# A change to a kernel

A Trainium2 kernel in Tile. Each change is traced through the code before it is run; then its result is given, and at the end why.

## The inputs

From the reference program:

~~~python
D_MODEL = 1024
BATCH = 1
SEQ = 512
DEPTH = 2
HEAD_DIM = 64
N_SLOTS = D_MODEL // HEAD_DIM
SB_HEADS = N_SLOTS // 2
SB_WIDTH = SB_HEADS * HEAD_DIM
DIFF_HEADS = N_SLOTS // 4
DIFF_VDIM = 2 * HEAD_DIM
DIFF_WIDTH = DIFF_HEADS * DIFF_VDIM
DIFF_QK_WIDTH = DIFF_HEADS * 2 * HEAD_DIM
EVEN_IN = 3 * SB_WIDTH + 2 * DIFF_QK_WIDTH + DIFF_WIDTH
DIL_HEADS = N_SLOTS
ODD_IN = 3 * DIL_HEADS * HEAD_DIM
DIL_BRANCHES = ((128, 1), (512, 4), (2048, 16))
W_MAX = 2048
Q_BLOCK = 128
NUM_BUCKETS = 32
MAX_DISTANCE = 128
D_FF = 4 * D_MODEL
PLE_DIM = 256
N_EVEN = (DEPTH + 1) // 2
N_ODD = DEPTH // 2
NORM_EPS = 1e-6
SUBLN_EPS = 1e-5
NEG = -1e30
kernel_name = "hybrid_stickbreak_diff_dilated_trunk"
_drawn_inputs = setup_inputs
def setup_inputs(seed: int = 0) -> dict:
    key = jax.random.key(seed)
    ks = jax.random.split(key, 24)
    nrm = jax.random.normal
    f32 = jnp.float32
    D = D_MODEL
    return {
        "x": nrm(ks[0], (BATCH, SEQ, D), f32),
        "p": nrm(ks[1], (DEPTH, BATCH, SEQ, PLE_DIM), f32),
        "t5_table": 0.5 * nrm(ks[2], (NUM_BUCKETS, N_SLOTS), f32),
        "w_in_even": nrm(ks[3], (N_EVEN, D, EVEN_IN), f32) * D ** -0.5,
        "w_out_even": nrm(ks[4], (N_EVEN, SB_WIDTH + DIFF_WIDTH, D), f32) * (SB_WIDTH + DIFF_WIDTH) ** -0.5,
        "lambda_q1": 0.1 * nrm(ks[5], (N_EVEN, HEAD_DIM), f32),
        "lambda_k1": 0.1 * nrm(ks[6], (N_EVEN, HEAD_DIM), f32),
        "lambda_q2": 0.1 * nrm(ks[7], (N_EVEN, HEAD_DIM), f32),
        "lambda_k2": 0.1 * nrm(ks[8], (N_EVEN, HEAD_DIM), f32),
        "subln_g": 1.0 + 0.02 * nrm(ks[9], (N_EVEN, DIFF_VDIM), f32),
        "w_in_odd": nrm(ks[10], (N_ODD, D, ODD_IN), f32) * D ** -0.5,
        "w_out_odd": nrm(ks[11], (N_ODD, DIL_HEADS * HEAD_DIM, D), f32) * (DIL_HEADS * HEAD_DIM) ** -0.5,
        "norm_mix_g": 1.0 + 0.02 * nrm(ks[12], (DEPTH, D), f32),
        "norm_mlp_g": 1.0 + 0.02 * nrm(ks[13], (DEPTH, D), f32),
        "w_mlp_up": nrm(ks[14], (DEPTH, D, D_FF), f32) * D ** -0.5,
        "w_mlp_down": nrm(ks[15], (DEPTH, D_FF, D), f32) * D_FF ** -0.5,
        "norm_ple_g": 1.0 + 0.02 * nrm(ks[16], (DEPTH, D), f32),
        "w_ple_gate": nrm(ks[17], (DEPTH, D, D), f32) * D ** -0.5,
        "w_ple_proj": nrm(ks[18], (DEPTH, PLE_DIM, D), f32) * PLE_DIM ** -0.5,
        "final_norm_g": 1.0 + 0.02 * nrm(ks[19], (D,), f32),
    }
def setup_inputs(seed=0):
    import zlib
    import numpy as np
    out = dict(_drawn_inputs(seed))
    spreads = {}
    factors = {'lambda_q1': 8.0,
     'lambda_k2': 2.956,
     'subln_g': 5.209,
     'norm_mix_g': 2.82,
     'norm_mlp_g': 2.744,
     'norm_ple_g': 8.0,
     'final_norm_g': 2.841}
    for name, (base, spread) in spreads.items():
        noise = np.random.default_rng([zlib.crc32(name.encode()), seed]).standard_normal(out[name].shape)
        drawn = base * np.exp(spread * noise) if base else spread * noise
        out[name] = __import__('jax').numpy.asarray(drawn.astype(out[name].dtype))
    for name, factor in factors.items():
        out[name] = (out[name] * factor).astype(out[name].dtype)
    return out
~~~

## The kernel

This version passes the check below.

~~~python
import math
from contextlib import ExitStack
import numpy as np
import concourse.bass as bass
import concourse.tile as tile
from concourse import mybir
from concourse.masks import make_identity
from concourse._compat import with_exitstack
F32 = mybir.dt.float32
F32R = mybir.dt.float32r
I32 = mybir.dt.int32
AF = mybir.ActivationFunctionType
ALU = mybir.AluOpType
AX = mybir.AxisListType
P = 128
D = 1024
S = 512
KT = D // P
QT = S // P
HD = 64
FF = 4 * D
PLE = 256
DEPTH = 2
NORM_EPS = 1e-6
SUBLN_EPS = 1e-5
LAMBDA_INIT = 0.8 - 0.6 * math.exp(-0.3 * 0)
BIG = 1e30
UL = 640
WARM = 16
PVLAG = 1
GROUPS = ((2, 3, 0, 1), (0, 1, 2, 3))
def _bucket(dist):
    n = np.maximum(dist, 0)
    nf = np.maximum(n, 1).astype(np.float32)
    large = 16 + (np.log(nf / np.float32(16)) / np.float32(math.log(8.0)) * np.float32(16)).astype(np.int32)
    return np.where(n < 16, n, np.minimum(large, 31))
def _consts():
    d = np.arange(UL) - P
    onehot = np.zeros((32, UL), np.float32)
    b = _bucket(d)
    onehot[b, np.arange(UL)] = 1.0
    offs = np.zeros((2, UL), np.float32)
    cnt = (
        ((d >= 0) & (d <= 128)).astype(np.int64)
        + ((d >= 0) & (d <= 512) & (d % 4 == 0))
        + ((d >= 0) & (d <= 2048) & (d % 16 == 0))
    )
    offs[0] = np.where(d >= 0, 0.0, BIG)
    offs[1] = np.where(cnt > 0, -np.log(np.maximum(cnt, 1)), BIG)
    return onehot, offs
@with_exitstack
def trunk(
    ctx: ExitStack,
    tc: tile.TileContext,
    xT, pT, gvec, t5_table, lambdas, w_in, w_outa, w_outb, w_up, w_down, w_gate, w_proj,
    final_norm_g, onehot, offs, out,
):
    nc = tc.nc
    uid = [0]
    def nm(s):
        uid[0] += 1
        return f"{s}_{uid[0]}"
    cpool = ctx.enter_context(tc.tile_pool(name="cpool", bufs=1))
    dpool = ctx.enter_context(tc.tile_pool(name="dpool", bufs=1, space=bass.MemoryType.DRAM))
    wpool = ctx.enter_context(tc.tile_pool(name="wpool", bufs=2))
    apool = ctx.enter_context(tc.tile_pool(name="apool", bufs=8))
    spool = ctx.enter_context(tc.tile_pool(name="spool", bufs=8))
    psum = ctx.enter_context(tc.tile_pool(name="psum", bufs=2, space=bass.MemoryType.PSUM))
    def const(shape, name, dtype=F32):
        return cpool.tile(shape, dtype, tag=name, name=name)
    T_BUFS = {"e": 4, "tmp": 1}
    def t2k(tag, pool=None, dtype=F32):
        return (pool or spool).tile([P, S], dtype, tag=tag, name=nm(tag), bufs=T_BUFS.get(tag, 2))
    def col(name="c"):
        return spool.tile([P, 1], F32, tag="col", name=nm(name), bufs=24)
    PS_BUFS = {"mm": 4, "sc": 2, "tp": 1, "pv": 1}
    def ps(tag):
        return psum.tile([P, S], F32, tag=tag, name=nm(tag), bufs=PS_BUFS[tag])
    wide = ["mm", "mm", "mm", "mm", "sc", "sc", "tp", "pv"]
    wide_i = [0]
    def ps_wide():
        t = ps(wide[wide_i[0] % 8])
        wide_i[0] += 1
        return t
    lo_eng = [nc.gpsimd]
    def wload(src):
        raw = wpool.tile([P, src.shape[-1]], F32, tag="raw", name=nm("raw"), bufs=2)
        nc.sync.dma_start(raw, src)
        return raw
    def wsplit(raw, i, nk, n, pool=None):
        bufs = 3 if pool is None else 4
        hi = (pool or wpool).tile([P, nk, n], F32R, tag="wh", name=nm("wh"), bufs=bufs)
        lo = (pool or wpool).tile([P, nk, n], F32R, tag="wl", name=nm("wl"), bufs=bufs)
        src = raw[:, i * nk * n:(i + 1) * nk * n].rearrange("p (k c) -> p k c", k=nk)
        nc.scalar.activation(hi, src, AF.Copy)
        lo_eng[0].tensor_tensor(lo, src, hi.bitcast(F32), op=ALU.subtract)
        return hi, lo
    def block(src, nk, n):
        raw = wload(src)
        return [wsplit(raw, i, nk, n) for i in range(src.shape[-1] // (nk * n))]
    def mm3(acc, lh, ll, rh, rl, start, stop):
        nc.tensor.matmul(acc, lh, rh, start=start, stop=False)
        nc.tensor.matmul(acc, lh, rl, start=False, stop=False)
        nc.tensor.matmul(acc, ll, rh, start=False, stop=stop)
    def lin(acc, wh, wl, ahl, k0, nk, start=True, stop=True):
        for k in range(nk):
            ah, al = ahl[k0 + k]
            mm3(acc, wh[:, k], wl[:, k], ah, al, start and k == 0, stop and k == nk - 1)
    def lin_units(accs, ws, ahl, k0, nk, outer):
        pairs = [(i, k) for k in range(nk) for i in range(len(accs))] if outer else \
            [(i, k) for i in range(len(accs)) for k in range(nk)]
        for i, k in pairs:
            ah, al = ahl[k0 + k]
            mm3(accs[i], ws[i][0][:, k], ws[i][1][:, k], ah, al, k == 0, k == nk - 1)
            yield 2.0
    def run(units):
        for _ in units:
            pass
    def interleave(units, total, steps):
        spent, at = 0.0, 0
        for cost in units:
            spent += cost
            while at < len(steps) and at * total < spent * len(steps):
                steps[at]()
                at += 1
        for step in steps[at:]:
            step()
    def split_tile(src, scale=None, bufs=8):
        hi = apool.tile([P, S], F32R, tag="hi", name=nm("hi"), bufs=bufs)
        lo = apool.tile([P, S], F32R, tag="lo", name=nm("lo"), bufs=bufs)
        if scale is None:
            nc.scalar.activation(hi, src, AF.Copy)
            nc.vector.tensor_tensor(lo, src, hi.bitcast(F32), op=ALU.subtract)
        else:
            nc.scalar.activation(hi, src, AF.Copy, scale=scale)
            nc.vector.scalar_tensor_tensor(lo, src, scale, hi.bitcast(F32), op0=ALU.mult, op1=ALU.subtract)
        return hi, lo
    ident = const([P, P], "ident")
    make_identity(nc, ident)
    ones_d = const([P, P], "ones_d")
    nc.vector.memset(ones_d, 1.0 / D)
    ones_r = const([P, P], "ones_r", F32R)
    nc.vector.tensor_copy(ones_r, ones_d)
    eps_n = const([P, 1], "eps_n")
    nc.vector.memset(eps_n, NORM_EPS)
    eps_s = const([P, 1], "eps_s")
    nc.vector.memset(eps_s, SUBLN_EPS)
    sbmask = const([P, P], "sbmask")
    nc.gpsimd.memset(sbmask, 0.0)
    nc.gpsimd.affine_select(
        out=sbmask, in_=sbmask, compare_op=ALU.is_gt, fill=-BIG, base=0,
        pattern=[[-1, P]], channel_multiplier=1,
    )
    def rsqrt(y, t, mean, eps, eps_t, scale=1.0, tables=None):
        ln = nc.scalar.activation(y, mean, AF.Ln, bias=eps_t, scale=scale)
        if tables is not None:
            order(ln.ins, tables)
        nc.scalar.activation(y, y, AF.Exp, scale=-0.5)
        nc.vector.tensor_tensor(t, y, y, op=ALU.mult)
        nc.vector.scalar_tensor_tensor(t, mean, eps / scale, t, op0=ALU.add, op1=ALU.mult)
        nc.vector.scalar_tensor_tensor(y, t, 3.0 / scale, y, op0=ALU.subtract, op1=ALU.mult)
    def use_tables(after):
        ins = nc.scalar.preload_act_table_set("natural_log_exp_and_others").ins
        for a in after:
            order(ins, a)
        return ins
    def order(later, earlier):
        tc.add_manual_dep(
            later, earlier.name,
            mybir.DependencyInfo(mybir.DependencyClass.NoSync, mybir.DependencyReason.DATA),
            reason="activation tables")
    class Norm:
        def __init__(self, kind, layer):
            self.kind, self.layer, self.hl, self.acc = kind, layer, {}, None
        def done(self, k, stats=True):
            self.hl[k] = split_tile(h[k], gcol(self.kind, self.layer, k))
            if stats:
                self.stats(k)
        def stats(self, k):
            if self.acc is None:
                self.acc = t2k("rstd")
                nc.scalar.activation(self.acc, h[k], AF.Square)
            else:
                sq = t2k("e")
                nc.scalar.activation(sq, h[k], AF.Square)
                nc.vector.tensor_tensor(self.acc, self.acc, sq, op=ALU.add)
        def finish(self, tables=None):
            mp = ps("tp")
            hi, lo = t2k("e", dtype=F32R), t2k("e", dtype=F32R)
            nc.scalar.activation(hi, self.acc, AF.Copy)
            nc.vector.tensor_tensor(lo, self.acc, hi.bitcast(F32), op=ALU.subtract)
            nc.tensor.matmul(mp, ones_r, hi, start=True, stop=False)
            nc.tensor.matmul(mp, ones_r, lo, start=False, stop=True)
            rsqrt(self.acc, t2k("e"), mp, NORM_EPS, eps_n, tables=tables)
            return self.acc
        def parts(self):
            return [self.hl[k] for k in range(KT)]
    def newton(y, x, t):
        nc.vector.tensor_tensor(t, y, y, op=ALU.mult)
        nc.vector.scalar_tensor_tensor(t, t, -0.5, x, op0=ALU.mult, op1=ALU.mult)
        nc.vector.scalar_tensor_tensor(y, t, 1.5, y, op0=ALU.add, op1=ALU.mult)
    def rsqrt_cols(dst, x, t):
        nc.vector.tensor_scalar(dst.bitcast(I32), x.bitcast(I32), 1, None, op0=ALU.arith_shift_right)
        nc.vector.tensor_scalar(
            dst.bitcast(I32), dst.bitcast(I32), -1, 0x5F3759DF, op0=ALU.mult, op1=ALU.add)
        for _ in range(3):
            newton(dst, x, t)
    def tok_cols(rstd):
        rp = ps("tp")
        for t in range(QT):
            nc.tensor.transpose(rp[:, t * P:(t + 1) * P], rstd[:, t * P:(t + 1) * P], ident)
        rc = spool.tile([P, QT], F32, tag="rcol", name=nm("rcol"), bufs=2)
        nc.vector.tensor_scalar(rc, rp.rearrange("p (t c) -> p t c", c=P)[:, :, 0], -0.5, None, op0=ALU.mult)
        return rc
    h = [const([P, S], f"h{k}") for k in range(KT)]
    gcols = const([P, 49], "gcols")
    gsub = const([P, 1], "gsub")
    neglam = const([P, 1], "neglam")
    def gcol(kind, layer, k):
        j = 16 * kind + 8 * layer + k
        return gcols[:, j:j + 1]
    nc.scalar.preload_act_table_set("natural_log_exp_and_others")
    warm = ps("mm")
    for _ in range(WARM):
        nc.tensor.matmul(warm[:, 0:P], ident, ident, start=True, stop=True)
    norm = Norm(0, 0)
    raw0 = wpool.tile([P, 2 * KT * P], F32, tag="raw", name=nm("raw"), bufs=2)
    nc.sync.dma_start(gcols, gvec)
    for k in range(KT):
        nc.sync.dma_start(h[k], xT[k])
        if k in (0, 1):
            half = slice(0, KT * P) if k == 0 else slice(KT * P, 2 * KT * P)
            nc.sync.dma_start(raw0[:, half], w_in[0, 0, :, half])
    blk0 = []
    for k in range(KT):
        norm.done(k, stats=False)
        if k in (0, 1):
            lo_eng[0] = nc.vector
            blk0.append(wsplit(raw0, len(blk0), KT, P))
            lo_eng[0] = nc.gpsimd
    for k in range(KT):
        norm.stats(k)
    urow = dpool.tile([2, 16, UL], F32, tag="urow", name="urow")
    def prepare():
        a, b, c, d = (t2k("e") for _ in range(4))
        lamt = t2k("tmp")[:, 0:4 * HD].rearrange("p (j c) -> p j c", j=4)
        nc.sync.dma_start(d[0:32, 384:400], t5_table)
        nc.sync.dma_start(a[0:32], onehot[:, 0:512])
        nc.sync.dma_start(d[0:32, 0:128], onehot[:, 512:640])
        for l, m in enumerate((b, c)):
            nc.sync.dma_start(m[0:16], bass.AP(tensor=offs.tensor, offset=offs.offset + l * UL, ap=[[0, 16], [1, 512]]))
        nc.sync.dma_start(
            d[0:16, 128:384].rearrange("p (l c) -> p l c", l=2),
            bass.AP(tensor=offs.tensor, offset=offs.offset + 512, ap=[[0, 16], [UL, 2], [1, 128]]))
        nc.sync.dma_start(lamt, bass.AP(tensor=lambdas.tensor, offset=lambdas.offset, ap=[[0, P], [HD, 4], [1, HD]]))
        for c0, src, offm in ((0, a[0:32], (b[0:16], c[0:16])),
                              (512, d[0:32, 0:128], (d[0:16, 128:256], d[0:16, 256:384]))):
            up = ps("sc")[0:16, 0:src.shape[-1]]
            nc.tensor.matmul(up, d[0:32, 384:400], src, start=True, stop=True)
            for l in range(2):
                nc.vector.scalar_tensor_tensor(offm[l], up, -1.0, offm[l], op0=ALU.mult, op1=ALU.add)
                nc.sync.dma_start(urow[l, :, c0:c0 + src.shape[-1]], offm[l])
        nc.vector.tensor_tensor(lamt[:, 0:2, :], lamt[:, 0:2, :], lamt[:, 2:4, :], op=ALU.mult)
        lsum = const([P, 2], "lsum")
        nc.vector.reduce_sum(lsum, lamt[:, 0:2, :], axis=AX.X)
        nc.scalar.activation(lsum, lsum, AF.Exp)
        nc.vector.tensor_tensor(neglam, lsum[:, 1:2], lsum[:, 0:1], op=ALU.subtract)
        nc.vector.tensor_scalar(neglam, neglam, -LAMBDA_INIT, None, op0=ALU.add)
        nc.vector.tensor_scalar(gsub, gcols[:, 48:49], -0.5 * (D // P) * (1.0 - LAMBDA_INIT), None, op0=ALU.mult)
    def mixer(layer, norm, nxt):
        st = ExitStack()
        mpool = st.enter_context(tc.tile_pool(name=f"mpool{layer}", bufs=2))
        NSLOT = 13
        pth = [mpool.tile([P, NSLOT, P], F32R, tag=f"pth{i}", name=nm("pth"), bufs=1) for i in range(2)]
        ptl = [mpool.tile([P, NSLOT, P], F32R, tag=f"ptl{i}", name=nm("ptl"), bufs=1) for i in range(2)]
        for t in pth + ptl:
            nc.gpsimd.memset(t[:, 11, :].bitcast(F32), 0.0)
        pt_i = [0]
        ahl = norm.parts()
        stat = {}
        def statistics():
            stat["rstd"] = norm.finish(use_tables(sig_tail) if layer else None)
            stat["rcol"] = tok_cols(stat["rstd"])
        nblk = [0]
        def next_block():
            nblk[0] += 1
            return w_in[layer, nblk[0] - 1]
        first = []
        oT = [mpool.tile([P, S], F32, tag=f"o{k}", name=nm("o"), bufs=1) for k in range(KT)]
        def project(g, cur):
            kind = "dil" if layer else ("sb" if g < 2 else "diff")
            start = not first
            first.append(g)
            v = mpool.tile([P, QT, 512], F32R, tag="v", name=nm("v"), bufs=2)
            def values():
                raw = wload(next_block())
                accs = [ps_wide() if start else ps("mm") for _ in range(QT)]
                for half in range(2):
                    wh, wl = wsplit(raw, half, 4, 256)
                    for t in range(QT):
                        for k in range(4):
                            ah, al = ahl[4 * half + k]
                            tk = slice(t * P, (t + 1) * P)
                            mm3(accs[t][:, 0:256], ah[:, tk], al[:, tk], wh[:, k], wl[:, k],
                                half == 0 and k == 0, half == 1 and k == 3)
                            yield 1.0
                        if half == 1:
                            evacuate_values(t, accs[t])
            def evacuate_values(t, acc):
                sc = stat["rcol"][:, t:t + 1]
                if kind == "diff":
                    src = acc[:, 0:256]
                    vh, vl = v[:, t, 0:256], v[:, t, 256:512]
                else:
                    src = acc[:, 0:256].rearrange("p (a c) -> p a c", a=4)
                    vv = v[:, t, :].rearrange("p (a b c) -> p a b c", a=4, b=2)
                    vh, vl = vv[:, :, 0, :], vv[:, :, 1, :]
                nc.scalar.activation(vh, src, AF.Copy, scale=sc)
                nc.vector.scalar_tensor_tensor(vl, src, sc, vh.bitcast(F32), op0=ALU.mult, op1=ALU.subtract)
            heads = []
            def queries_keys():
                qscale = -0.5 * HD ** -0.5 if kind == "sb" else 0.5 * HD ** -0.5
                qk = []
                for isq in (True, False):
                    src = next_block()
                    blk = blk0 if isq and start and not layer else block(src, KT, P)
                    accs = [ps_wide() if start else ps("mm") for _ in range(2)]
                    if start:
                        yield from lin_units(accs, blk, ahl, 0, KT, isq)
                        if isq:
                            statistics()
                        for i, acc in enumerate(accs):
                            evacuate(isq, i, acc, qk, qscale)
                    else:
                        for i, acc in enumerate(accs):
                            yield from lin_units([acc], [blk[i]], ahl, 0, KT, False)
                            evacuate(isq, i, acc, qk, qscale)
            def evacuate(isq, i, acc, qk, qscale):
                rstd = stat["rstd"]
                f = t2k("tmp")
                nc.vector.scalar_tensor_tensor(f, acc, qscale if isq else -0.5, rstd, op0=ALU.mult, op1=ALU.mult)
                lower, upper = slice(0, 64), slice(64, 128)
                if isq:
                    qq = []
                    for a, b in ((lower, upper), (upper, lower)):
                        q = mpool.tile([P, S], F32R, tag="qq", name=nm("qq"), bufs=6)
                        nc.scalar.activation(q[a], f[a], AF.Copy)
                        nc.vector.tensor_tensor(q[b], f[a], q[a].bitcast(F32), op=ALU.subtract)
                        qq.append(q)
                    qk.append(qq)
                else:
                    kl = mpool.tile([P, S], F32R, tag="kl", name=nm("kl"), bufs=3)
                    for s, (a, b) in enumerate(((lower, upper), (upper, lower))):
                        kh = mpool.tile([P, S], F32R, tag="kh", name=nm("kh"), bufs=6)
                        nc.scalar.activation(kh[a], f[a], AF.Copy)
                        nc.scalar.activation(kh[b], f[a], AF.Copy)
                        nc.vector.tensor_tensor(kl[a], f[a], kh[a].bitcast(F32), op=ALU.subtract)
                        heads.append((qk[i][s], kh, kl, a))
            cur.extend((g, kind, v, heads))
            if start:
                wide_i[0] = 0
                yield from queries_keys()
                yield from values()
            else:
                yield from values()
                yield from queries_keys()
        def scores(hd, i):
            q, kh, kl, a = hd
            n = max(256, P * (i + 1))
            sp = ps("sc")
            qs = slice(i * P, (i + 1) * P)
            nc.tensor.matmul(sp[:, 0:n], q[:, qs], kh[:, 0:n], start=True, stop=False)
            nc.tensor.matmul(sp[:, 0:n], q[a, qs], kl[a, 0:n], start=False, stop=True)
            return sp
        def load_bias(slot):
            bt = mpool.tile([P, S], F32, tag="bias", name=nm("bias"), bufs=2)
            src = bass.AP(tensor=urow.tensor, offset=urow.offset + (layer * 16 + slot) * UL + 1, ap=[[1, P], [1, S]])
            nc.sync.dma_start(bt, src)
            return bt
        def soft(hd, bt, i):
            n = P * (i + 1)
            sp = scores(hd, i)
            e = t2k("e")
            mn, s, r = col("mn"), col("s"), col("r")
            nc.vector.tensor_tensor_reduce(
                e[:, 0:n], sp[:, 0:n], bt[:, 0:n][:, ::-1], op0=ALU.add, op1=ALU.min,
                scale=1.0, scalar=3e38, accum_out=mn)
            nc.scalar.activation(e[:, 0:n], e[:, 0:n], AF.Exp, scale=-1.0, bias=mn, accum_out=s)
            nc.vector.reciprocal(r, s)
            return e, r
        def transpose_in(e, i, pt):
            n = P * (i + 1)
            tp = ps("tp")
            for j in range(i + 1):
                nc.tensor.transpose(tp[:, j * P:(j + 1) * P], e[:, j * P:(j + 1) * P], ident)
            src = tp[:, 0:n].rearrange("p (j c) -> p j c", c=P)
            dh = pth[pt][:, i:i + 3 * i + 1:3, :]
            dl = ptl[pt][:, i:i + 3 * i + 1:3, :]
            nc.scalar.activation(dh, src, AF.Copy)
            nc.vector.tensor_tensor(dl, src, dh.bitcast(F32), op=ALU.subtract)
        def pv(parts):
            op = ps("pv")
            nmm = len(parts) * QT
            c = 0
            for j in range(QT):
                s0, q0 = (11, 256) if j == 3 else (4 * j, P * j)
                for stat, pt in parts:
                    mov = pt[:, s0:3 * j + 4, :].rearrange("p a b -> p (a b)")
                    nc.tensor.matmul(op[:, q0:S], stat(j), mov, start=c == 0, stop=c == nmm - 1)
                    c += 1
            return op
        def attend(g, kind, v, heads):
            LAG = 2
            nh = 2 if kind == "diff" else 4
            pts = [(pt_i[0] + x) % 2 for x in range(nh)]
            pt_i[0] += nh
            bias, ready = {}, {}
            def weights(x, i):
                n = P * (i + 1)
                if kind == "diff":
                    if i == 0:
                        slot = 8 + 2 * (2 * (g - 2) + x)
                        bias[x] = [load_bias(slot + m) for m in range(2)]
                    e0, r0 = soft(heads[2 * x], bias[x][0], i)
                    e1, r1 = soft(heads[2 * x + 1], bias[x][1], i)
                    nc.vector.tensor_scalar(e1[:, 0:n], e1[:, 0:n], r1, neglam, op0=ALU.mult, op1=ALU.mult)
                    nc.vector.scalar_tensor_tensor(
                        e0[:, 0:n], e0[:, 0:n], r0, e1[:, 0:n], op0=ALU.mult, op1=ALU.add)
                    return e0
                if kind == "dil":
                    if i == 0:
                        bias[x] = load_bias(4 * g + x)
                    e, r = soft(heads[x], bias[x], i)
                    nc.vector.tensor_scalar(e[:, 0:n], e[:, 0:n], r, None, op0=ALU.mult)
                    return e
                sp = scores(heads[x], i)
                dg = slice(i * P, (i + 1) * P)
                nc.vector.tensor_tensor(sp[:, dg], sp[:, dg], sbmask, op=ALU.add)
                e = t2k("e")
                kp = t2k("e")
                nc.scalar.activation(e[:, 0:n], sp[:, 0:n], AF.Sigmoid)
                sg = nc.scalar.activation(kp[:, 0:n], sp[:, 0:n], AF.Sigmoid, scale=-1.0)
                sig_tail[:] = [sg.ins]
                kr = kp[:, 0:n][:, ::-1]
                nc.vector.tensor_tensor_scan(kr, kr, kr, 1.0, op0=ALU.mult, op1=ALU.bypass)
                nc.vector.tensor_tensor(e[:, 0:n - 1], e[:, 0:n - 1], kp[:, 1:n], op=ALU.mult)
                return e
            def combine(x):
                hi, lo = pth[pts[x]], ptl[pts[x]]
                if kind == "diff":
                    vh = lambda j: v[:, j, P * x:P * x + P]
                    vl = lambda j: v[:, j, 256 + P * x:256 + P * x + P]
                    op = pv([(vh, hi), (vh, lo), (vl, hi)])
                    o = oT[2 * g + x]
                    nc.scalar.activation(o, op, AF.Copy)
                    return
                vs = lambda j: v[:, j, P * x:P * x + P]
                op = pv([(vs, hi), (vs, lo)])
                a = slice(64 * (x % 2), 64 * (x % 2) + 64)
                b = slice(64 - 64 * (x % 2), 128 - 64 * (x % 2))
                o = oT[2 * g + x // 2]
                nc.scalar.activation(o[a], op[b], AF.Copy)
                nc.vector.tensor_tensor(o[a], op[a], o[a], op=ALU.add)
            def subnorm(x):
                o = oT[2 * g + x]
                sq, rs = t2k("tmp2"), t2k("tmp2")
                nc.scalar.activation(sq, o, AF.Square)
                mp = ps("pv")
                nc.tensor.matmul(mp, ones_d, sq, start=True, stop=True)
                rsqrt(rs, sq, mp, SUBLN_EPS, eps_s, scale=float(D // P))
                nc.vector.scalar_tensor_tensor(o, o, gsub, rs, op0=ALU.mult, op1=ALU.mult)
            def step(n):
                if n < QT * nh:
                    ready[n] = weights(n // QT, n % QT)
                m = n - LAG
                if 0 <= m < QT * nh:
                    transpose_in(ready.pop(m), m % QT, pts[m // QT])
                m = n - LAG - PVLAG
                if m >= 0 and m % QT == QT - 1 and m // QT < nh:
                    combine(m // QT)
                m -= 1
                if kind == "diff" and m >= 0 and m % QT == QT - 1 and m // QT < nh:
                    subnorm(m // QT)
            return [(lambda n=n: step(n)) for n in range(QT * nh + LAG + PVLAG + (kind == "diff"))]
        groups = GROUPS[layer]
        tiles = [2 * g + d for g in groups for d in range(2)]
        ohl = []
        def out_first():
            ohl.extend(split_tile(oT[k]) for k in tiles[0:6])
            for c in range(4):
                for i, ws in enumerate(block(w_outa[layer, c], 6, P)):
                    acc = ps("mm")
                    yield from lin_units([acc], [ws], ohl, 0, 6, False)
                    nc.vector.tensor_tensor(h[2 * c + i], h[2 * c + i], acc, op=ALU.add)
        cur = []
        run(project(groups[0], cur))
        if layer == 0:
            prepare()
        for g in groups[1:]:
            steps = attend(*cur)
            cur = []
            interleave(project(g, cur), 96.0, steps)
        interleave(out_first(), 66.0, attend(*cur))
        ohl += [split_tile(oT[k]) for k in tiles[6:8]]
        for c, (wh, wl) in enumerate(block(w_outb[layer], 2, 512)):
            for i in range(4):
                acc = ps_wide()
                cs = slice(i * P, (i + 1) * P)
                lin(acc, wh[:, :, cs], wl[:, :, cs], ohl, 6, 2)
                nc.vector.tensor_tensor(h[4 * c + i], h[4 * c + i], acc, op=ALU.add)
                nxt.done(4 * c + i)
        st.close()
    def mlp(layer, fpool, norm, nxt):
        ahl = norm.parts()
        rstd = None
        NCH = 4
        for ch in range(NCH):
            uhl = []
            for c in range(4):
                blk = block(w_up[layer, 4 * ch + c], KT, P)
                accs = [ps_wide() for _ in range(2)]
                run(lin_units(accs, blk, ahl, 0, KT, ch == 0 and c == 0))
                if rstd is None:
                    rstd = norm.finish(use_tables(sig_tail) if layer == 0 else None)
                for acc in accs:
                    u = t2k("u", fpool)
                    nc.vector.scalar_tensor_tensor(u, acc, 0.0, rstd, op0=ALU.max, op1=ALU.mult)
                    nc.scalar.activation(u, u, AF.Square, scale=0.5)
                    uh = fpool.tile([P, S], F32R, tag="uh", name=nm("uh"), bufs=12)
                    ul = fpool.tile([P, S], F32R, tag="ul", name=nm("ul"), bufs=12)
                    nc.scalar.activation(uh, u, AF.Copy)
                    nc.vector.tensor_tensor(ul, u, uh.bitcast(F32), op=ALU.subtract)
                    uhl.append((uh, ul))
            for c in range(4):
                blk = block(w_down[layer, 4 * ch + c], KT, P)
                for i in range(2):
                    acc = ps_wide()
                    lin(acc, blk[i][0], blk[i][1], uhl, 0, KT)
                    nc.vector.tensor_tensor(h[2 * c + i], h[2 * c + i], acc, op=ALU.add)
                    if ch == NCH - 1:
                        nxt.done(2 * c + i)
    def ple_input(layer, fpool):
        phl = []
        for k in range(2):
            pf = fpool.tile([P, S], F32, tag=f"pf{k}", name=nm("pf"), bufs=1)
            nc.sync.dma_start(pf, pT[layer, k])
            hi = fpool.tile([P, S], F32R, tag=f"ph{k}", name=nm("ph"), bufs=1)
            lo = fpool.tile([P, S], F32R, tag=f"pl{k}", name=nm("pl"), bufs=1)
            nc.scalar.activation(hi, pf, AF.Copy)
            nc.vector.tensor_tensor(lo, pf, hi.bitcast(F32), op=ALU.subtract)
            phl.append((hi, lo))
        return phl
    def ple_proj(layer, fpool):
        phl = ple_input(layer, fpool)
        pj = []
        for c, (wh, wl) in enumerate(block(w_proj[layer], 2, 512)):
            for i in range(4):
                acc = ps_wide()
                sl = slice(i * P, (i + 1) * P)
                for k in range(2):
                    if layer < DEPTH - 1:
                        mm3(acc, wh[:, k, sl], wl[:, k, sl], phl[k][0], phl[k][1], k == 0, k == 1)
                    else:
                        mm3(acc, phl[k][0][:, sl], phl[k][1][:, sl], wh[:, k], wl[:, k], k == 0, k == 1)
                t = fpool.tile([P, S], F32, tag=f"pj{4 * c + i}", name=nm("pj"), bufs=1)
                nc.scalar.activation(t, acc, AF.Copy)
                pj.append(t)
        return pj
    def ple_t(layer, fpool, pj, norm, nxt):
        ahl = norm.parts()
        for c in range(4):
            blk = block(w_gate[layer, c], KT, P)
            accs = [ps_wide() for _ in range(2)]
            run(lin_units(accs, blk, ahl, 0, KT, c == 0))
            if c == 0:
                rstd = norm.finish()
            for i, acc in enumerate(accs):
                k = 2 * c + i
                gt = t2k("gt", fpool)
                nc.vector.tensor_tensor(gt, acc, rstd, op=ALU.mult)
                sg = nc.scalar.activation(gt, gt, AF.Sigmoid, scale=-0.5)
                sig_tail[:] = [sg.ins]
                nc.vector.tensor_tensor(gt, gt, pj[k], op=ALU.mult)
                nc.vector.tensor_tensor(h[k], h[k], gt, op=ALU.add)
                nxt.done(k)
    def ple_final(layer, fpool, pj, norm):
        gb = fpool.tile([P, D], F32, tag="gb", name=nm("gb"), bufs=1)
        nc.sync.dma_start(gb, bass.AP(tensor=final_norm_g.tensor, offset=final_norm_g.offset, ap=[[0, P], [1, D]]))
        ahl = norm.parts()
        hk = []
        for t in range(QT):
            ht = fpool.tile([P, D], F32, tag=f"ht{t}", name=nm("ht"), bufs=1)
            for c in range(2):
                tp = ps("tp")
                for k in range(4):
                    nc.tensor.transpose(tp[:, k * P:(k + 1) * P], h[4 * c + k][:, t * P:(t + 1) * P], ident)
                nc.vector.tensor_copy(ht[:, 512 * c:512 * c + 512], tp)
            hk.append(ht)
        ssq = [fpool.tile([P, 3], F32, tag=f"ssq{t}", name=nm("ssq"), bufs=1) for t in range(QT)]
        done = []
        def finish(t, r, after=()):
            cp = nc.scalar.activation(hk[t][:, 0:512], hk[t][:, 0:512], AF.Copy, scale=r)
            nc.sync.dma_start(out[0, t * P:(t + 1) * P, 0:512], hk[t][:, 0:512])
            sc = nc.vector.scalar_tensor_tensor(
                hk[t][:, 512:1024], hk[t][:, 512:1024], r, gb[:, 512:1024], op0=ALU.mult, op1=ALU.mult)
            if after:
                order(cp.ins, after[0].ins)
                order(sc.ins, after[1].ins)
            nc.sync.dma_start(out[0, t * P:(t + 1) * P, 512:1024], hk[t][:, 512:1024])
        for c in range(2):
            gw = []
            for half in range(2):
                raw = wload(w_gate[layer, 2 * c + half])
                for b in range(2):
                    gw.append(wsplit(raw, b, 2, 512, pool=fpool))
            parts = [[(0, 512)]] * QT if c == 0 else [[(0, 512)]] * (QT - 1) + [[(0, 256), (256, 256)]]
            accs = [[ps_wide() for _ in pt] for pt in parts]
            def contract(t, b, i):
                tk = slice(t * P, (t + 1) * P)
                c0, n = parts[t][i]
                wh, wl = gw[b]
                for k in range(2):
                    ah, al = ahl[2 * b + k]
                    mm3(accs[t][i][:, 0:n], ah[:, tk], al[:, tk], wh[:, k, c0:c0 + n], wl[:, k, c0:c0 + n],
                        b == 0 and k == 0, b == 3 and k == 1)
            if c == 0:
                for b in range(4):
                    for t in range(QT):
                        contract(t, b, 0)
                    if b == 1:
                        rcol = tok_cols(norm.finish())
            for t in range(QT):
                last = c == 1 and t == QT - 1
                for i, (c0, n) in enumerate(parts[t]):
                    if c == 1:
                        for b in range(4):
                            contract(t, b, i)
                    gt = t2k("gt", fpool)[:, 0:n]
                    hs = hk[t][:, 512 * c + c0:512 * c + c0 + n]
                    sg = nc.scalar.activation(gt, accs[t][i][:, 0:n], AF.Sigmoid, scale=rcol[:, t:t + 1])
                    nc.vector.tensor_tensor(gt, gt, pj[4 * c + t][:, c0:c0 + n], op=ALU.mult)
                    ad = nc.vector.tensor_tensor(hs, hs, gt, op=ALU.add)
                    nc.scalar.activation(gt, hs, AF.Square, accum_out=ssq[t][:, c + i:c + i + 1])
                if c == 0:
                    nc.gpsimd.tensor_tensor(hk[t][:, 0:512], hk[t][:, 0:512], gb[:, 0:512], op=ALU.mult)
                    continue
                m, r, w = (spool.tile([P, 1], F32, tag="fin", name=nm("fin"), bufs=6) for _ in range(3))
                sq = ssq[t]
                nc.vector.tensor_tensor(m, sq[:, 0:1], sq[:, 1:2], op=ALU.add)
                nc.vector.tensor_scalar(m, m, 1.0 / D, NORM_EPS, op0=ALU.mult, op1=ALU.add)
                if last:
                    tables = use_tables([sg.ins])
                    ln = nc.scalar.activation(r, sq[:, 2:3], AF.Ln, scale=1.0 / D, bias=m)
                    order(ln.ins, tables)
                    ex = nc.scalar.activation(r, r, AF.Exp, scale=-0.5)
                    nc.vector.scalar_tensor_tensor(m, sq[:, 2:3], 1.0 / D, m, op0=ALU.mult, op1=ALU.add)
                    newton(r, m, w)
                else:
                    rsqrt_cols(r, m, w)
                done.append((t, r))
                if t < QT - 2:
                    finish(*done.pop())
        for t, r in done[::-1]:
            finish(t, r, () if t == QT - 1 else (ex, ad))
    sig_tail = []
    for layer in range(DEPTH):
        n_mlp, n_ple, n_next = Norm(1, layer), Norm(2, layer), Norm(0, layer + 1)
        mixer(layer, norm, n_mlp)
        with tc.tile_pool(name=f"ppool{layer}", bufs=1) as ppool:
            lo_eng[0] = nc.vector
            pj = ple_proj(layer, ppool)
            with tc.tile_pool(name=f"fpool{layer}", bufs=1) as fpool:
                mlp(layer, fpool, n_mlp, n_ple)
            with tc.tile_pool(name=f"gpool{layer}", bufs=1) as gpool:
                if layer < DEPTH - 1:
                    ple_t(layer, gpool, pj, n_ple, n_next)
                else:
                    ple_final(layer, gpool, pj, n_ple)
        norm = n_next
        lo_eng[0] = nc.gpsimd
def _pack(w, rows, c0, n, subs, split_rows=False):
    t = np.stack([w[r * P:(r + 1) * P, c0:c0 + n] for r in rows], axis=1)
    if split_rows:
        t = t.reshape(P, subs, len(rows) // subs, n)
    else:
        t = t.reshape(P, len(rows), subs, n // subs).transpose(0, 2, 1, 3)
    return t.reshape(P, -1)
def _feeds(a):
    tiles = [[2 * g + d for g in gs for d in range(2)] for gs in GROUPS]
    all8 = range(KT)
    w_in = []
    for layer, w in enumerate((a["w_in_even"][0], a["w_in_odd"][0])):
        blocks = []
        for j, g in enumerate(GROUPS[layer]):
            if layer:
                q, k, v = 256 * g, D + 256 * g, 2 * D + 256 * g
            elif g < 2:
                q, k, v = 256 * g, 512 + 256 * g, 1024 + 256 * g
            else:
                q, k, v = 1536 + 256 * (g - 2), 2048 + 256 * (g - 2), 2560 + 256 * (g - 2)
            qk = [_pack(w, all8, c, 256, 2) for c in (q, k)]
            vv = [_pack(w, all8, v, 256, 2, True)]
            blocks += vv + qk if j else qk + vv
        w_in.append(blocks)
    w_out = (a["w_out_even"][0], a["w_out_odd"][0])
    up, down, gate, proj = (a[n] for n in ("w_mlp_up", "w_mlp_down", "w_ple_gate", "w_ple_proj"))
    layers = range(DEPTH)
    gs = [a[n].reshape(DEPTH * KT, P) for n in ("norm_mix_g", "norm_mlp_g", "norm_ple_g")] + [a["subln_g"]]
    onehot, offs = _consts()
    feeds = {
        "xT": a["x"][0].T.reshape(KT, P, S),
        "pT": a["p"][:, 0].transpose(0, 2, 1).reshape(DEPTH, 2, P, S),
        "gvec": np.concatenate(gs, axis=0).T,
        "t5_table": a["t5_table"],
        "lambdas": np.concatenate([a[n] for n in ("lambda_q1", "lambda_q2", "lambda_k1", "lambda_k2")], axis=0),
        "w_in": np.array(w_in),
        "w_outa": np.array([[_pack(w_out[l], tiles[l][:6], 256 * c, 256, 2) for c in range(4)] for l in layers]),
        "w_outb": np.array([_pack(w_out[l], tiles[l][6:], 0, D, 2) for l in layers]),
        "w_up": np.array([[_pack(up[l], all8, 256 * c, 256, 2) for c in range(16)] for l in layers]),
        "w_down": np.array([[_pack(down[l], range(8 * ch, 8 * ch + 8), 256 * c, 256, 2)
                             for ch in range(4) for c in range(4)] for l in layers]),
        "w_gate": np.array([[_pack(gate[0], all8, 256 * c, 256, 2) for c in range(4)],
                            [_pack(gate[1], range(4 * hf, 4 * hf + 4), 512 * c, 512, 2, True)
                             for c in range(2) for hf in range(2)]]),
        "w_proj": np.array([_pack(proj[l], range(2), 0, D, 2) for l in layers]),
        "final_norm_g": a["final_norm_g"],
        "onehot": onehot,
        "offs": offs,
    }
    return {n: np.ascontiguousarray(v) for n, v in feeds.items()}
_OUTS = [((1, S, D), "float32")]
def kernel(**inputs):
    import concourse.bacc as _bacc
    import concourse.tile as _tile
    from concourse.bass_utils import run_bass_kernel_spmd as _run
    nc = _bacc.Bacc("TRN2", target_bir_lowering=False, num_devices=1)
    arrays, args = {}, []
    for name, a in _feeds({n: np.asarray(v) for n, v in inputs.items()}).items():
        arrays[f"in_{name}_dram"] = a
        args.append(nc.dram_tensor(f"in_{name}_dram", a.shape, mybir.dt.from_np(a.dtype), kind="ExternalInput").ap())
    for i, (shape, dtype) in enumerate(_OUTS):
        dt = mybir.dt.from_np(np.dtype(dtype))
        args.append(nc.dram_tensor(f"out_{i}_dram", shape, dt, kind="ExternalOutput").ap())
    with _tile.TileContext(nc) as tc:
        trunk(tc, *args)
    r = _run(nc, [arrays], core_ids=[0])
    return r.results[0]["out_0_dram"]
~~~

## The check

Each version is built for the chip and then run in the instruction-level simulator with its race detector on. The run must end, and the outputs must be finite and agree with the reference within bounds. A version can fail by a data race, a semaphore race, a deadlock, NaN or inf, wrong values, a read of memory that it has not written, or a refusal by the build. The simulator fills memory that was never written with NaN and refuses most reads of bytes that still belong to an earlier tile. Tile gives a tile its slot at its first write; tiles of one tag take their slots in the order in which the code first writes them, while other ready work may be reordered; a deadlock over slots is found when the kernel is built.

## Change 1, to the kernel above

~~~diff
--- before.py
+++ after.py
@@ -73,10 +73,10 @@
         return (pool or spool).tile([P, S], dtype, tag=tag, name=nm(tag), bufs=T_BUFS.get(tag, 2))
     def col(name="c"):
         return spool.tile([P, 1], F32, tag="col", name=nm(name), bufs=24)
-    PS_BUFS = {"mm": 4, "sc": 2, "tp": 1, "pv": 1}
+    PS_BUFS = {"mm": 3, "sc": 3, "tp": 1, "pv": 1}
     def ps(tag):
         return psum.tile([P, S], F32, tag=tag, name=nm(tag), bufs=PS_BUFS[tag])
-    wide = ["mm", "mm", "mm", "mm", "sc", "sc", "tp", "pv"]
+    wide = ["mm", "mm", "mm", "sc", "sc", "sc", "tp", "pv"]
     wide_i = [0]
     def ps_wide():
         t = ps(wide[wide_i[0] % 8])
@@ -294,25 +294,27 @@
             v = mpool.tile([P, QT, 512], F32R, tag="v", name=nm("v"), bufs=2)
             def values():
                 raw = wload(next_block())
-                accs = [ps_wide() if start else ps("mm") for _ in range(QT)]
+                banks = [ps_wide() if start else ps("mm") for _ in range(QT // 2)]
+                accs = [b[:, c:c + 256] for b in banks for c in (0, 256)]
                 for half in range(2):
                     wh, wl = wsplit(raw, half, 4, 256)
                     for t in range(QT):
                         for k in range(4):
                             ah, al = ahl[4 * half + k]
                             tk = slice(t * P, (t + 1) * P)
-                            mm3(accs[t][:, 0:256], ah[:, tk], al[:, tk], wh[:, k], wl[:, k],
-                                half == 0 and k == 0, half == 1 and k == 3)
+                            mm3(accs[t], ah[:, tk], al[:, tk], wh[:, k], wl[:, k],
+                                half == 0 and k == 0 and t % 2 == 0, half == 1 and k == 3 and t % 2 == 1)
                             yield 1.0
-                        if half == 1:
+                        if half == 1 and t % 2 == 1:
+                            evacuate_values(t - 1, accs[t - 1])
                             evacuate_values(t, accs[t])
             def evacuate_values(t, acc):
                 sc = stat["rcol"][:, t:t + 1]
                 if kind == "diff":
-                    src = acc[:, 0:256]
+                    src = acc
                     vh, vl = v[:, t, 0:256], v[:, t, 256:512]
                 else:
-                    src = acc[:, 0:256].rearrange("p (a c) -> p a c", a=4)
+                    src = acc.rearrange("p (a c) -> p a c", a=4)
                     vv = v[:, t, :].rearrange("p (a b c) -> p a b c", a=4, b=2)
                     vh, vl = vv[:, :, 0, :], vv[:, :, 1, :]
                 nc.scalar.activation(vh, src, AF.Copy, scale=sc)
~~~

### Trace

1. The diff, hunk by hunk.
 - `PS_BUFS` goes from mm 4, sc 2 to mm 3, sc 3. tp 1 and pv 1 stay.
 - `wide` becomes `["mm", "mm", "mm", "sc", "sc", "sc", "tp", "pv"]`. `ps_wide` is context and unchanged.
 - `values()` takes `QT // 2` PSUM tiles in place of `QT`. `accs` are 256-column views, two per tile.
 - The `mm3` start flag gains `t % 2 == 0`, the stop flag gains `t % 2 == 1`, and the evacuations of t-1 and t come together after odd t.
 - `evacuate_values` takes `acc` already cut to 256 columns.

2. PSUM space. A `[P, S]` F32 tile is 512 * 4 = 2048 bytes, one bank. The tags take 3 + 3 + 1 + 1 = 8 banks, and PSUM has 8 banks per partition. The pool fits exactly, as 4 + 2 + 1 + 1 did.

3. The views. With QT = 4, `banks` has 2 tiles, and `accs` is b0[:, 0:256], b0[:, 256:512], b1[:, 0:256], b1[:, 256:512]. Each matmul output is 256 fp32 columns in one bank. For "diff", `src = acc` is [128, 256], matching `v[:, t, 0:256]`. Otherwise `acc.rearrange("p (a c) -> p a c", a=4)` gives [128, 4, 64], matching `vv[:, :, 0, :]`, where v's 512 columns split as 4 * 2 * 64. The shapes agree.

4. Two accumulation groups in one bank: does one destroy the other? Order of writes to b0:
 - half 0, t=0, k=0: the first matmul of `mm3` has start=True. It clears the bits of the whole bank over the quadrants written (all four) and overwrites columns 0:256. The rest of t=0 adds there.
 - half 0, t=1, k=0: start is False. Columns 256:512 have clear bits, so the matmul overwrites and sets them; the later ones add.
 - half 1, t=0 then t=1: no start anywhere, so all add.
 - b1 goes the same way with t=2 and t=3.
 The Trainium skill's PSUM page allows exactly this: `first_mm` only on the first matmul issued in the bank, the groups using disjoint columns. Matmuls start and complete in program order. Old bits left by an earlier tile in the slot are cleared by the t=0 start. The values are right, provided the t=1 matmul is not scheduled ahead of the t=0 one. Both use the same `wh`, `wl` and `ahl` tiles and the t=0 one comes first in the code, so nothing printed favours the later one.

5. Stop flags. Only t=1 and t=3 at half 1, k=3 carry stop. The skill states that `last_mm` has no observable effect on the hardware, and the t=0 columns are read only after t=1 has stopped the bank. `evacuate_values(t - 1, ...)` stands after the t=1 matmuls in code order.

6. Could PE write the bank while ACT or DVE reads it? In the printed order, all matmuls to b0 precede the evacuation of both halves. The two readers, `nc.scalar.activation(vh, ...)` and the DVE op for `vl`, read one tile, and Tile serializes two engines on one bank within a tensor. The next tile in the slot waits for the release. This closes for races.

7. Slots of "mm" at 3 in the steady state. In `values()` of a later group, 2 tiles are held until half 1. Then `queries_keys` takes 2 more. The third slot is free for the first; the second waits for b0's release, whose evacuation needs only `stat["rcol"]`, already computed. Layer 0's `out_first` uses `ps("mm")` one at a time. No cycle appears. "sc" at 3 only gives `scores` more room.

8. Start group, run by hand. `wide_i[0] = 0` is set in `project`.
 - Queries: calls 0, 1 give mm, mm.
 - `statistics()` uses "tp" for `mp` and then `rp`, through `ps`, without moving the counter.
 - Keys: calls 2, 3 give mm, sc. The third mm slot is free apart from `warm`, already spent.
 - Values: calls 4, 5 give sc, tp. "tp" was last held by `rp`, which is read by `tensor_scalar` before the values' second tile is needed.
 The counter stands at 6 after the start group. It used to stand at 8, since values took four.

9. The index into the list. `ps_wide` reads `t = ps(wide[wide_i[0] % 8])`. How long is the new list? Entries: mm (0), mm (1), mm (2), sc (3), sc (4), tp (5), pv (6). That is 7 entries, with valid indices 0 to 6. The modulus is still 8, so a remainder of 7 is reachable. The banks say three "sc", the list names two. Does any call reach remainder 7?

10. Following the counter in layer 0.
 - After `project(groups[0], cur)` it is 6.
 - `prepare()` uses `ps("sc")`, not `ps_wide`.
 - Groups 1 to 3 have `start` False, so they use `ps("mm")`. `attend` uses sc, tp and pv through `ps`.
 - `out_first` uses `ps("mm")`.
 - The closing loop over `block(w_outb[layer], 2, 512)` calls `acc = ps_wide()`, 2 * 4 = 8 times. At c=0, i=0 the index is 6 % 8 = 6, tag "pv". At c=0, i=1 the index is 7 % 8 = 7, and `wide[7]` on a 7-entry list raises IndexError.
 No line resets the counter between; the only `wide_i[0] = 0` is under `if start:`. Nothing catches the exception. It arises while `trunk` is traced in `with _tile.TileContext(nc)`, before scheduling or simulation.

11. Remaining calls, briefly. Even with another parity, `mlp` calls `ps_wide` 2 * 4 + 8 times per chunk, `ple_proj` 8 times, so remainder 7 would be met anyway. The failure depends on no schedule or data.

12. Weighing. The shared-bank accumulation, the views, the evacuation order and the slots of "mm" hold up. The list of 7 entries under a modulus of 8 fails with certainty at the second `ps_wide` of layer 0's last output block, while the kernel is being constructed. No instruction is ever run, so no race, wrong value or NaN can come first. The forecast is that building the kernel stops with an out-of-range list index, which falls under refusal by the build.

Verdict before the run: the build refuses it (chance of passing: 3 in 100).

### Result

The version deadlocked.

~~~text
DeadlockException: Deadlock detected!
Tile tp_646_3018 (needed by I-3023, InstMatmult from kernel.py::192) is waiting for a slot of tag 'tp' of pool 'psum' (bufs=1); all of that tag's slots are held by tp_644_2967.
Tile raw_716_3453 (needed by I-3454, InstDMACopy from kernel.py::88) is waiting for a slot of tag 'raw' of pool 'wpool' (bufs=2); all of that tag's slots are held by raw_702_3329, raw_709_3391.
Tile wh_705_3335 (needed by I-3337, InstActivation from kernel.py::95) is waiting for a slot of tag 'wh' of pool 'wpool' (bufs=3); all of that tag's slots are held by wh_696_3269, wh_698_3273, wh_703_3331.
If the tiles on a line above must be live at the same time, raise bufs= for their tag or give some of them another tag.
  line 746, in kernel: with _tile.TileContext(nc) as tc:
~~~

## Trying a fix

No index error came: the names run past step 10's point. Counting `nm` calls, tp_644 is the first of layer 0's two `mlp` accumulators, and tp_646 is `mp` in `Norm.finish` (line 192). The accumulator keeps the only tp slot until it is multiplied by `rstd`; `rstd` needs `mp`, which waits for that slot. The raw and wh lines follow from this. `banks` with `QT // 2` set it off: the start group makes 6 `ps_wide` calls, formerly 8. After 8 calls in `w_outb` and 8 in `ple_proj` the counter is 22, remainder 6, which fell on tp. A repair must bring the counter back to a multiple of 8. Resetting it after the start group also mends the `Norm.finish` calls in `ple_t`, `ple_final` and both `mlp`s.

~~~diff
--- before.py
+++ after.py
@@ -364,4 +364,5 @@
                 yield from queries_keys()
                 yield from values()
+                wide_i[0] = 0
             else:
                 yield from values()
~~~

With the reset, `w_outb`, `ple_proj` and each `mlp` chunk take eight or sixteen tiles, so the first two accumulators before every `Norm.finish` come from mm and tp stays free. In `ple_final` the four tiles before `finish` avoid tp too. The reset adds no bank and no tile. What remains is the tighter mm count of 3 and the two sums sharing one bank, which the deadlock has kept from being simulated; both look sound by the code order. Chance of passing: 88 in 100.

The patched version passed the check.

The run confirms that the reset removes the slot deadlock and that the shared banks give right values in the simulator; the patched version was not run on a chip. It cures the fault and gives up nothing of the change. "A repair must bring the counter back to a multiple of 8" is too strong: remainders 1 and 2 also keep the accumulators live at `norm.finish` off `tp`.

## Why change 1 failed

A tile of a one-slot tag must not stay live across a request for that tag when its own release depends on the request. The slot rule is in the check's text and the message; the circle is in the code. The kernel before the change was protected only by placement: each `norm.finish` with live `ps_wide` tiles began its tiles at remainder 0, away from "tp".

On a chip. The build stops while the instructions are being ordered, so no program exists and nothing reaches a chip.

The trace in hindsight. Step 9 does not hold for the list that ran. A list of seven entries would have raised the IndexError of step 10 in layer 0's last output block, yet the build got past that block and `ple_proj`, into `mlp`. The diff above prints eight entries, mm three times, sc three times, tp, pv, and step 9 dropped one sc; the run agrees with the diff: `tp_644` puts tp at remainder 6, and three sc are as in `PS_BUFS`. With that list the IndexError of steps 10 to 12 could not arise, and index 6 in step 10 is tp, not pv. Step 8's values tiles are then sc and sc, not sc and tp.

Step 8 had the decisive fact, that the counter stands at 6 instead of 8, and step 10 carried 6 to the output block. Step 11 then met `mlp` only as a tally of calls, which is right at 16 per chunk. It never asked which tags the accs hold when `rstd = norm.finish(...)` runs. Laying `accs = [ps_wide() for _ in range(2)]` at remainders 6 and 7 beside `mp = ps("tp")` and the evacuation by `rstd` shows the circle. In the failing version `ple_t` and `ple_final` also reach `norm.finish` with live accs that began at remainder 6; the patched version moves them to remainder 0 as well.

To carry over. When a change alters how many tiles a shared rotating tag list hands out, carry the counter forward to every later place where a tag is requested while live rotated tiles may hold all of its slots (here its only one), and check that one of those slots can be freed without that request.
